# A change to a kernel

A Trainium2 kernel in raw Bass. Each change is traced through the code before it is run; then its result is given, and at the end why.

## The inputs

From the reference program:

~~~python
D_MODEL = 2048
BATCH = 1
SEQ = 256
DEPTH = 1
DEC_BATCH = 8
DEC_SEQ = 8
PAST_LEN = 256
PAGE_SIZE = 128
HEAD_DIM = 128
NSA_HEADS = 8
NSA_KV_HEADS = 2
NSA_GROUP = NSA_HEADS // NSA_KV_HEADS
CMP_LEN = 32
CMP_STRIDE = 16
SEL_BLOCK = 64
SEL_TOP_N = 16
WINDOW = 512
FORCE_BONUS = 1.0e4
MOBA_HEADS = 4
MOBA_BLOCK = 256
MOBA_TOP_K = 3
MEM_HEADS = 4
N_MEM = 256
NSA_Q_BLOCK = 64
MOBA_Q_BLOCK = 32
NSA_WIDTH = NSA_HEADS * HEAD_DIM
NSA_KV_WIDTH = NSA_KV_HEADS * HEAD_DIM
MOBA_WIDTH = MOBA_HEADS * HEAD_DIM
MEM_WIDTH = MEM_HEADS * HEAD_DIM
N_BRANCH = 3
IN_SPLITS = (NSA_WIDTH, 2 * NSA_KV_WIDTH, 2 * NSA_KV_WIDTH, 2 * NSA_KV_WIDTH, 3 * NSA_HEADS, NSA_WIDTH,
             MOBA_WIDTH, 2 * MOBA_WIDTH, MOBA_WIDTH, MEM_WIDTH, MEM_WIDTH, N_BRANCH * D_MODEL)
IN_WIDTH = sum(IN_SPLITS)
RMS_EPS = 1e-6
NEG_INF = -1e30
kernel_name = 'hybrid_nsa_moba_memory_step'
_drawn_inputs = setup_inputs
def setup_inputs(seed: int = 0) -> dict:
    key = jax.random.key(seed)
    ks = jax.random.split(key, 24)
    f32 = jnp.float32
    n_pages = PAST_LEN // PAGE_SIZE
    n_pool = (5 * DEC_BATCH * n_pages + 3) // 4
    win_rows = min(WINDOW, PAST_LEN)
    def nrm(k, shape, scale):
        return jax.random.normal(k, shape, f32) * scale
    page_table = jax.random.permutation(ks[0], n_pool)[:DEC_BATCH * n_pages].reshape(DEC_BATCH, n_pages).astype(jnp.int32)
    return {
        'x_prompt': nrm(ks[1], (BATCH, SEQ, D_MODEL), 1.0),
        'x_sample': nrm(ks[2], (DEC_BATCH, DEC_SEQ, D_MODEL), 1.0),
        'cache_cmp_kv': nrm(ks[3], (DEPTH, n_pool, PAGE_SIZE, 2, NSA_KV_HEADS, HEAD_DIM), 1.0),
        'cache_sel_kv': nrm(ks[4], (DEPTH, n_pool, PAGE_SIZE, 2, NSA_KV_HEADS, HEAD_DIM), 1.0),
        'cache_moba_kv': nrm(ks[5], (DEPTH, n_pool, PAGE_SIZE, 2, MOBA_HEADS, HEAD_DIM), 1.0),
        'cache_win_kv': nrm(ks[6], (DEPTH, DEC_BATCH, win_rows, 2, NSA_KV_HEADS, HEAD_DIM), 1.0),
        'cache_mem_kv': nrm(ks[7], (DEPTH, DEC_BATCH, N_MEM, 2, MEM_HEADS, HEAD_DIM), 1.0),
        'page_table': page_table,
        'mem_prompt': nrm(ks[8], (BATCH, N_MEM, D_MODEL), 1.0),
        'norm_g': 1.0 + nrm(ks[9], (DEPTH, D_MODEL), 0.1),
        'w_in': nrm(ks[10], (DEPTH, D_MODEL, IN_WIDTH), D_MODEL ** -0.5),
        'phi_pos': nrm(ks[11], (DEPTH, 2, CMP_LEN, HEAD_DIM), 0.1),
        'phi_w1': nrm(ks[12], (DEPTH, 2, CMP_LEN, HEAD_DIM, HEAD_DIM), (CMP_LEN * HEAD_DIM) ** -0.5),
        'phi_w2': nrm(ks[13], (DEPTH, 2, HEAD_DIM, HEAD_DIM), HEAD_DIM ** -0.5),
        'mem_norm_g': 1.0 + nrm(ks[14], (DEPTH, D_MODEL), 0.1),
        'w_mem_kv': nrm(ks[15], (DEPTH, D_MODEL, 2 * MEM_WIDTH), D_MODEL ** -0.5),
        'w_br_nsa': nrm(ks[16], (DEPTH, NSA_WIDTH, D_MODEL), NSA_WIDTH ** -0.5),
        'w_br_moba': nrm(ks[17], (DEPTH, MOBA_WIDTH, D_MODEL), MOBA_WIDTH ** -0.5),
        'w_br_mem': nrm(ks[18], (DEPTH, MEM_WIDTH, D_MODEL), MEM_WIDTH ** -0.5),
        'w_out': nrm(ks[19], (DEPTH, D_MODEL, D_MODEL), D_MODEL ** -0.5),
        'final_norm_g': 1.0 + nrm(ks[20], (D_MODEL,), 0.1),
    }
def setup_inputs(seed=0):
    import zlib
    import numpy as np
    out = dict(_drawn_inputs(seed))
    spreads = {}
    factors = {'phi_pos': 5.805}
    for name, (base, spread) in spreads.items():
        noise = np.random.default_rng([zlib.crc32(name.encode()), seed]).standard_normal(out[name].shape)
        drawn = base * np.exp(spread * noise) if base else spread * noise
        out[name] = jnp.asarray(drawn.astype(out[name].dtype))
    for name, factor in factors.items():
        out[name] = (out[name] * factor).astype(out[name].dtype)
    return out
~~~

## The kernel

This version passes the check below. Parts that the changes do not touch are left out, as marked.

~~~python
import numpy as np
import concourse.bass as bass
from concourse import mybir
from contextlib import ExitStack
P = 128
D_MODEL, SEQ, DEC_BATCH, DEC_SEQ, PAST, PAGE = 2048, 256, 8, 8, 256, 128
HD, NSA_H, GROUPS, MOBA_H, MEM_H, N_MEM = 128, 8, 2, 4, 4, 256
REP = NSA_H // GROUPS
CMP_LEN, CMP_STRIDE = 32, 16
N_CMP = SEQ // CMP_STRIDE - 1
EPS = 1e-6
NEG = -1e30
KB = D_MODEL // P
N_SMP = DEC_BATCH * DEC_SEQ
TOK = SEQ + N_SMP
HEADS = NSA_H + MOBA_H + MEM_H
PAGES = PAST // PAGE
KEYS_S = PAST + DEC_SEQ
# ... lines 19 to 24 left out
NGP = 32
# ... lines 26 to 34 left out
AX = mybir.AxisListType.X
class Chain:
# ... lines 37 to 50 left out
    def link(self, ins):
        self.wait(self.add(ins))
    def settle(self):
        self.n, self.at = self.n + self.at, 0
def build(nc, A):
    ctx = ExitStack()
    with ctx:
        def sem(name):
            return ctx.enter_context(nc.semaphore(name))
        BASE = 16512
        LIMIT = 229344
        ctx.enter_context(nc.sbuf_tensor("arena", [P, (LIMIT - BASE) // 4 - 64], f32))
        top = [BASE]
# ... lines 64 to 67 left out
        def fixed(name, shape, dt=f32):
            t = at(name, shape, dt, top[0])
            top[0] += -(-4 * int(np.prod(shape[1:])) // 32) * 32
            return t
# ... lines 72 to 76 left out
        ident = fixed("ident", [P, P])
# ... lines 78 to 85 left out
        gate_smp = fixed("gate_smp", [P, DEC_BATCH])
        gate_smpc = fixed("gate_smpc", [64, DEC_BATCH])
# ... lines 88 to 90 left out
        nmx = fixed("nmx", [P, 8])
        sums = fixed("sums", [P, 8])
        rsc = fixed("rsc", [P, 8])
# ... lines 94 to 97 left out
        q_smp = fixed("q_smp", [P, DEC_BATCH, HEADS, DEC_SEQ])
        k_smp = fixed("k_smp", [P, 8, N_SMP])
        F = top[0]
        Z_, O_, Q_, K_, V_, G_ = F, F + 20480, F + 40960, F + 61440, F + 81920, F + 94208
# ... lines 102 to 127 left out
        o_t = at("o_t", [P, HEADS, TOK], f32, O_)
# ... lines 129 to 133 left out
        top[0] = K_
        p_sel = fixed("p_sel", [P, 384])
        p_win = fixed("p_win", [P, 384])
        p_x = fixed("p_x", [P, 2, SEQ])
        assert top[0] <= K_ + 4 * 4 * TOK
        top[0] = G_ + 4608
        pt_ab = fixed("pt_ab", [P, 2, 512])
        pt_x = fixed("pt_x", [P, 2, SEQ])
        vc_g = fixed("vc_g", [P, P])
# ... lines 143 to 152 stand in the diff
        assert top[0] <= V_
        top[0] = V_
        vs_sel = fixed("vs_sel", [P, 2, 2 * P])
        vs_win = fixed("vs_win", [P, 2, 2 * P])
        vs_moba = fixed("vs_moba", [P, 2, 4 * P])
        vs_mem = fixed("vs_mem", [P, 2, 4 * P])
# ... lines 159 to 172 stand in the diff
        assert top[0] <= F
        top[0] = K_ + 40960
        bt = fixed("bt", [P, 3, TOK])
        top[0] = Z_
# ... lines 177 to 184 left out
        W, (S0, S1, S2, P0, P1, OB) = bank[:2], bank[2:]
        gate_dram = nc.dram_tensor("gate_scratch", [N_SMP, NG], f32, kind="Internal").ap()
        vc_dram = nc.dram_tensor("vc_scratch", [2 * DEC_BATCH * N_CMP, P], f32, kind="Internal").ap()
        vnew_dram = nc.dram_tensor("vnew_scratch", [N_SMP, 8 * P], f32, kind="Internal").ap()
# ... lines 189 to 205 left out
        (b_staged, kt_in, vs_in, bs_ready, vcs_ready, vcs_copied, vcs_wr, bmax_rdy, bexp_done, bp_ready, bpt_ready, bpt_copied, brow_ready,
         brow_copied, bo_ready, bo_copied, pad_zero, new_zero, pc_zero, pb_zero, bias_in) = [
            sem(n) for n in ("b_staged kt_in vs_in bs_ready vcs_ready vcs_copied vcs_wr bmax_rdy bexp_done bp_ready bpt_ready bpt_copied "
# ... lines 209 to 212 left out
        dve_chain = sem("dve_chain")
# ... lines 214 to 227 left out
        def high_blocks(q0, q1, half):
            return by_position(c_hi, q0, q1, half)
        def cross_rows(i, q):
            flat = p_x[:].rearrange("p q n -> p (q n)")
# ... lines 232 to 237 stand in the diff
                sp.wait_ge(lo_ready[u], j + 1)
                sp.dma_start(raw[:, u, :, :].rearrange("p k c -> p (k c)"),
                             A["stream"][bass.ds(j * 2 + u, 1), :, :].rearrange("a p c -> p (a c)")
                             ).then_inc(raw_ready[u], 16)
            def weight_tiles(j0, j1):
                with sp.Fori(j0, j1) as j:
                    for u in range(2):
                        weight_tile(u, j)
            def memory_rows(n):
                sp.dma_start(m_t[:, 4 * n:4 * n + 4, :], A["m_t"][:, 4 * n:4 * n + 4, :]).then_inc(m_in[n], 16)
# ... lines 248 to 254 left out
            for u in range(2):
                sp.sem_inc(raw_ready[u], 16)
            for n, (k0, k1) in enumerate(HEAD):
                sp.dma_start(raw[:, 0, k0:k1, :].rearrange("p k c -> p (k c)"), A["stream"][0, :, k0 * P:k1 * P]).then_inc(raw0_in[n], 16)
                if n:
                    sp.dma_start(x_t[:, (k0 + k1) // 2:k1, :], A["x_t"][:, (k0 + k1) // 2:k1, :]).then_inc(x_in[n], 16)
# ... lines 261 to 263 left out
            sp.wait_ge(mm_done[0], 2)
# ... lines 265 to 270 left out
            for u in range(2):
                sp.wait_ge(mm_done[u], J_MEM + 5)
            sp.wait_ge(pages_in, 16)
# ... lines 274 to 279 left out
            sp.wait_ge(lo_ready[1], J_V + 1)
            for n in range(4):
                sp.dma_start(raw[:, 1, 4 * n:4 * n + 4, :].rearrange("p k c -> p (k c)"),
                             A["stream"][2 * J_V + 1, :, 4 * n * P:(4 * n + 4) * P]).then_inc(v_raw_in[n], 16)
            sp.sem_inc(raw_ready[1], 16)
            weight_tiles(J_V + 1, J_Z + 1)
            weight_tile(0, J_Z + 1)
            def load_keys(b):
                for n in range(PAGES):
# ... lines 289 to 295 stand in the diff
            def load_values(b):
                for n in range(PAGES):
                    page = page_of(b, n)
                    sp.dma_start(vs_sel[:, n, :], A["sel_v"][bass.ds(page, 1)].rearrange("a p c -> p (a c)")).then_inc(vs_in, 16)
# ... lines 300 to 306 stand in the diff
                weight_tile(1, J_Z + i + 1)
                if i == NSA_H - 1:
# ... lines 309 to 315 stand in the diff
                    sp.wait_ge(s_ready, 3 * NSA_H)
                    sp.wait_ge(kv_out, 32)
# ... lines 318 to 324 stand in the diff
                if b + 1 < DEC_BATCH:
                    sp.wait_ge(brow_ready, b + 1)
# ... lines 327 to 333 stand in the diff
            for n, (h, k0, k1) in enumerate(OUT_PARTS):
                sp.wait_ge(y_rdy, n + 1)
                sp.dma_start(A["y_out"][h, :, k0:k1, :], y_out[:, h, k0:k1, :]).then_inc(y_wr, 16)
            sp.wait_ge(y_wr, 16 * len(OUT_PARTS))
        @block.gpsimd
        def _(pool):
# ... lines 340 to 346 left out
            for dst, name in ((w_phi2, "phi_w2"), (dist, "dist"), (mask_cmp, "mask_cmp"),
                              (vis_cmp, "vis_cmp"), (slopes, "slopes"), (ident, "ident")):
                pool.dma_start(dst[:], A[name]).then_inc(consts_in, 16)
# ... lines 350 to 353 left out
            for k in range(3):
                for h in range(NSA_H):
                    if k == 0:
                        dst = gate_smpc[h * DEC_SEQ:(h + 1) * DEC_SEQ, :]
                    else:
                        r0 = (k - 1) * 64 + h * DEC_SEQ
                        dst = gate_smp[r0:r0 + DEC_SEQ, :]
                    with nc.allow_non_contiguous_dma(reason="few gates"):
                        pool.dma_start(dst, src[k, h]).then_inc(gate_rd, 16)
# ... lines 363 to 367 left out
            pool.dma_start(A["mem_out"][0:4].rearrange("t p c -> p t c"), kv_t[:, 12:16, 0:N_MEM]).then_inc(kv_out, 16)
# ... lines 369 to 375 left out
                pool.wait_ge(v_out[u], 48)
            nc.gpsimd.tensor_copy(q_smp[:].rearrange("p b h t -> p h b t"), q_t[:, :, SEQ:TOK].rearrange("p h (b t) -> p h b t", t=DEC_SEQ)).then_inc(smp_saved, 1)
            nc.gpsimd.tensor_copy(k_smp[:], kv_t[:, 4:12, SEQ:TOK]).then_inc(smp_saved, 1)
# ... lines 379 to 399 stand in the diff
            for u in range(2):
                pool.wait_ge(mm_done[u], J_OUT + 1)
            pool.dma_start(y_t[:], A["x_t"]).then_inc(y_in, 16)
# ... lines 403 to 415 left out
        def _(act):
            def split_hi(u, j):
                act.wait_ge(raw_ready[u], j * 16 + 16)
                act.wait_ge(mm_done[u], j + 1)
                nc.scalar.activation(w_hi[:, u], raw[:, u], ACT.Copy).then_inc(hi_ready[u], 1)
# ... lines 421 to 426 left out
            def high_part(hi, x, gain, k0, k1, done):
                for kb in range(k0, k1):
                    nc.scalar.activation(hi[:, kb, :], x[:, kb, :], ACT.Identity, scale=gains[:, gain, kb:kb + 1]).then_inc(done, 1)
# ... lines 430 to 434 left out
            def first_high(n):
                act.wait_ge(raw1_in[n], 16)
                nc.scalar.activation(w_hi[:, 1, 4 * n:4 * n + 4], raw[:, 1, 4 * n:4 * n + 4], ACT.Copy).then_inc(hi1_rdy, 1)
# ... lines 438 to 468 left out
            nc.scalar.activation(inv_m[:], rt[:, 0, 0:N_MEM], ACT.Sqrt).then_inc(rms_r, 1)
# ... lines 470 to 472 left out
            nc.scalar.activation(gate_rows[:], P0[:, 0:384].rearrange("p (n c) -> p n c", c=P)[:, :, 0:NG],
                                 ACT.Tanh, scale=0.5).then_inc(g_tanh, 1)
# ... lines 475 to 491 left out
            for n in range(2):
                nc.scalar.activation(mem_rows[:, n, :], (S2, OB)[n][:], ACT.Copy, scale=st[:, 10 + n:11 + n]).then_inc(v_rows_rdy, 2)
# ... lines 494 to 500 left out
            def cmp_high(c, q0, q1, half=None):
                src, dst = raw_blocks(c, q0, q1, half), high_blocks(q0, q1, half)
                nc.scalar.activation(dst, src, ACT.Copy).then_inc(c_hi_rdy, 1)
# ... lines 504 to 513 left out
            def hidden_tanh(c):
                act.wait_ge(hid_x, c + 1)
                nc.scalar.activation(he[:, c, 0:270], hx[:, c, 0:270], ACT.Tanh, scale=0.5).then_inc(hid_e, 1)
# ... lines 517 to 529 left out
            for n in range(4):
                act.wait_ge(v_raw_in[n], 16)
                nc.scalar.activation(w_hi[:, 1, 4 * n:4 * n + 4], raw[:, 1, 4 * n:4 * n + 4], ACT.Copy).then_inc(v_hi_rdy, 1)
            act.sem_inc(hi_ready[1], 1)
            act.wait_ge(vcs_ready, 1)
            nc.scalar.activation(vc_rows[0:DEC_BATCH * N_CMP].rearrange("p n e -> p (n e)"), S0[0:DEC_BATCH * N_CMP, 0:2 * P], ACT.Copy).then_inc(vcs_copied, 1)
            act.wait_ge(vcs_copied, 1)
            for n in range(2):
                act.dma_start(vc_dram[n * DEC_BATCH * N_CMP:(n + 1) * DEC_BATCH * N_CMP, :], vc_rows[0:DEC_BATCH * N_CMP, n, :]).then_inc(vcs_wr, 16)
# ... lines 539 to 543 left out
            def softmax_rows(p, n, bias):
                nc.scalar.activation(p, p, ACT.Exp, bias=bias, accum_out=sums[:, n:n + 1]).then_inc(exp_done, 1)
            with act.Fori(0, 3) as k:
                value_pair(k)
            def prompt_exps(i):
# ... lines 549 to 552 left out
                softmax_rows(p_sel[:, 0:128], 2, nmx[:, 2:3])
                softmax_rows(p_sel[:, 128:384], 3, nmx[:, 3:4])
                act.wait_ge(max_rdy, i * 4 + 3)
                softmax_rows(p_win[:, 0:128], 4, nmx[:, 4:5])
                softmax_rows(p_win[:, 128:384], 5, nmx[:, 5:6])
                act.wait_ge(max_rdy, i * 4 + 4)
# ... lines 559 to 572 stand in the diff
                if i + u:
                    act.wait_ge(z_done, i * 2 + u)
                nc.scalar.activation(z_tmp[:], z_t[:, i * 2 + u, :], ACT.Tanh, scale=0.5).then_inc(z_tanh, 1)
            prompt_exps(0)
# ... lines 577 to 579 left out
            for i in range(NSA_H):
                act.wait_ge(pt_ready, i * 3 + 2)
                nc.scalar.activation(pt_ab[:, 1, :], P1[:], ACT.Copy).then_inc(pt_win_copied, 1)
# ... lines 583 to 585 left out
                nc.scalar.activation(o_t[:, i + NSA_H, 0:SEQ], OB[:, SEQ:2 * SEQ], ACT.Copy).then_inc(o_copied, 1)
# ... lines 587 to 591 left out
            def gate0_tile(u, b):
                split_hi(u, b + (J_G0 + 1))
                act.wait_ge(w_free[u], b + (J_G0 + 2))
                nc.scalar.activation(g0_t[:, b * 2 + u, :], g0_t[:, b * 2 + u, :], ACT.Tanh, scale=0.5).then_inc(g0_rdy, 1)
            for b in range(DEC_BATCH):
                gate0_tile(0, b)
                if b + 1 < DEC_BATCH:
# ... lines 599 to 606 stand in the diff
                    act.wait_ge(oz_rdy, h + 1)
                    nc.scalar.activation(oz_hi[:, h, :], oz[:, h % 2, :], ACT.Copy).then_inc(oz_hi_rdy, 1)
            oz_high(0, 4)
            for k in range(KB // 2):
                for br in range(2):
                    for u in range(2):
                        split_hi(u, k * 3 + (J_MRG + br + 1))
                        act.wait_ge(w_free[u], k * 3 + (J_MRG + br + 2))
                        nc.scalar.activation(g12[:, u, br, :], g12[:, u, br, :], ACT.Tanh, scale=0.5).then_inc(g12_rdy[u], 1)
                        if k == 0 and br * 2 + u < 3:
                            oz_high(4 + 4 * (br * 2 + u), 8 + 4 * (br * 2 + u))
                for u in range(2):
                    split_hi(u, k * 3 + (J_MRG + 3))
                    act.wait_ge(mrg_rdy, k * 2 + u + 1)
                    nc.scalar.activation(mrg_hi[:, k * 2 + u, :], bt[:, 0, :], ACT.Copy).then_inc(mrg_hi_rdy, 1)
            def gained_block(kb):
                act.wait_ge(w_free[kb % 2], kb // 2 + (J_OUT + 2))
                nc.scalar.activation(y_out[:, :, kb, :], y_t[:, kb, :].rearrange("p (h c) -> p h c", h=2), ACT.Copy,
                                     scale=gains[:, 2, kb:kb + 1]).then_inc(y_gained, 1)
            def gained_half(u, h):
                kb = KB - 2 + u
                act.wait_ge(y_put, 2 * h + u + 1)
                nc.scalar.activation(y_out[:, h, kb, :], y_t[:, kb, h * HALF:(h + 1) * HALF], ACT.Copy, scale=gains[:, 2, kb:kb + 1]).then_inc(y_gained, 1)
# ... lines 630 to 647 left out
        def _(dve):
            ch = Chain(dve, dve_chain)
# ... lines 650 to 674 left out
            def key_tile(n, bk, j):
                dve.wait_ge(mm_done[n % 2], j + 2)
                nc.vector.tensor_tensor(kv_t[:, 4 + n, :], bk[:, 0:TOK], inv[:], ALU.mult).then_inc(w_free[n % 2], 1)
# ... lines 678 to 776 left out
            for k in range(2):
                for u in range(2):
# ... lines 779 to 781 left out
                    rows = kv_t[:, 2 * k + u, 0:SEQ].rearrange("p (g n s) -> p g s n", g=PAGES, s=CMP_STRIDE)
# ... lines 783 to 790 left out
            def cmp_low(c, q0, q1, count, half=None):
                src, high, dst = raw_blocks(c, q0, q1, half), high_blocks(q0, q1, half), low_blocks(c, q0, q1, half)
# ... lines 793 to 803 left out
            def hidden_in(c):
                first, second = ((S0, P0), (S1, P1))[c]
                rows = hx[:, c, 0:270].rearrange("p (q n) -> p q n", n=N_CMP)
# ... lines 807 to 809 left out
                nc.vector.scalar_tensor_tensor(rows, second[:, 0:288].rearrange("p (q n) -> p q n", n=CMP_STRIDE)[:, :, 1:CMP_STRIDE],
                                               st[:, c:c + 1], rows, ALU.add, ALU.add).then_inc(hid_x, 1)
# ... lines 812 to 838 left out
            nc.vector.tensor_copy(kc[:].rearrange("p s n -> p (s n)"), S2[:, 0:270]).then_inc(kc_rdy, 1)
            dve.wait_ge(kv_out, 32)
            dve.wait_ge(smp_saved, 2)
            for g in range(GROUPS):
                own = S2[:, (2 * DEC_BATCH + g) * N_CMP:(2 * DEC_BATCH + g + 1) * N_CMP]
                nc.vector.tensor_copy(kv_t[:, 3 + g, TOK - N_CMP:TOK], own)
                nc.vector.tensor_copy(kv_t[:, 4 + g, SEQ:SEQ + N_CMP], own).then_inc(kc_rdy, 1)
            def prompt_softmax(i):
# ... lines 847 to 851 left out
                nc.vector.reduce_max(nmx[:, 0:2], p_c[:, :, 0:N_CMP], AX, negate=True).then_inc(max_rdy, 1)
                ch.link(nc.vector.scalar_tensor_tensor(p_sel[:], dist[:, 128:512], slope, S0[:, N_CMP:384 + N_CMP], ALU.mult, ALU.add))
                nc.vector.reduce_max(nmx[:, 2:3], p_sel[:, 0:128], AX, negate=True)
                nc.vector.reduce_max(nmx[:, 3:4], p_sel[:, 128:384], AX, negate=True).then_inc(max_rdy, 1)
# ... lines 856 to 858 left out
                nc.vector.reduce_max(nmx[:, 5:6], p_win[:, 128:384], AX, negate=True).then_inc(max_rdy, 1)
                if i % REP == 0:
                    nc.vector.tensor_copy(vc_g[0:N_CMP, :], S1[0:N_CMP, 384:512]).then_inc(vc_rdy, 1)
                dve.wait_ge(s_ready, i * 3 + 3)
                if i < MOBA_H:
# ... lines 864 to 866 left out
                    nc.vector.reduce_max(nmx[:, 7:8], cross_rows(i, 1), AX, negate=True).then_inc(max_rdy, 1)
                else:
# ... lines 869 to 871 left out
                    nc.vector.reduce_max(nmx[:, 6:8], p_x[:], AX, negate=True).then_inc(max_rdy, 1)
# ... lines 873 to 882 left out
                scale_p(p_win[:, 128:384], 5, 1, 2).then_inc(p_ready, 1)
                dve.wait_ge(exp_done, i * 8 + 8)
                ch.link(nc.vector.reciprocal(rsc[:, 6:8], sums[:, 6:8]))
# ... lines 886 to 913 stand in the diff
            dve.wait_ge(kv_out, 32)
            dve.wait_ge(hid_rdy, 2)
            nc.vector.memset(vc_g[:], 0.0).then_inc(pc_zero, 1)
# ... lines 917 to 934 left out
            for i in range(NSA_H):
                dve.wait_ge(pt_ready, i * 3 + 1)
                nc.vector.tensor_copy(pt_ab[:, 0, :], P0[:]).then_inc(pt_copied, 1)
                dve.wait_ge(pt_ready, i * 3 + 3)
                cols = 384 if i < MOBA_H else 512
                nc.vector.tensor_copy(pt_x[:].rearrange("p n q -> p (n q)")[:, 0:cols], S2[:, 0:cols]).then_inc(pt_copied, 1)
                z_scaled(0, i)
                if i + 1 < NSA_H:
                    prompt_softmax(i + 1)
# ... lines 944 to 952 stand in the diff
                z_gated(1, i)
            def gate0_scaled(u, b):
                dve.wait_ge(mm_done[u], b + (J_G0 + 2))
# ... lines 956 to 970 stand in the diff
                dve.wait_ge(bo_ready, b + 1)
                dve.wait_ge(bo_copied, 3 * b + 2)
                nc.vector.tensor_tensor(o_t[:, 0:NSA_H, SEQ + b * DEC_SEQ:SEQ + (b + 1) * DEC_SEQ],
                                        OB[:, 0:64].rearrange("p (h t) -> p h t", t=DEC_SEQ),
                                        o_win[:].rearrange("p (h t) -> p h t", t=DEC_SEQ), ALU.add).then_inc(bo_copied, 1)
# ... lines 976 to 988 left out
            dve.wait_ge(o_copied, NSA_H)
            dve.wait_ge(bo_copied, 3 * DEC_BATCH)
# ... lines 991 to 1029 left out
            def half_added(u, h):
                slot = y_t[:, KB - 2 + u, h * HALF:(h + 1) * HALF]
                bk = ((P0, P1), (S2, OB))[h][u]
# ... lines 1033 to 1095 left out
        def _(pe):
# ... lines 1097 to 1168 left out
            for t in range(4):
                u, j = t % 2, J_MEM + 2 + t // 2
                pe.wait_ge(lo_ready[u], j + 2)
                for i in range(4):
                    kb = 4 * t + i
                    high, low = (w[:, u, 4 * i:4 * i + 4, :].rearrange("p k c -> p (k c)") for w in (w_hi, w_lo))
                    for n in range(2):
                        out, rows = (S2, OB)[n], slice(n * P, (n + 1) * P)
# ... lines 1177 to 1213 left out
            def first_value_pair():
                part(0, J_V, h_hi, h_lo, TOK, ALL)
                pe.wait_ge(hid_rdy, 2)
                for n in range(2):
                    rows = hid[:, 1, n * DEC_BATCH * N_CMP:(n + 1) * DEC_BATCH * N_CMP]
# ... lines 1219 to 1273 left out
            def prompt_values(i):
# ... lines 1275 to 1287 left out
                if i < MOBA_H:
                    flat = pt_x[:].rearrange("p n q -> p (n q)")
                    nc.tensor.matmul(OB[:, SEQ:2 * SEQ], v_rows[:, 0, (i + 4) * P:(i + 5) * P], flat[:, 0:SEQ], start=True, stop=False)
                    mm = nc.tensor.matmul(OB[:, SEQ + P:2 * SEQ], v_rows[:, 1, (i + 4) * P:(i + 5) * P], flat[:, SEQ:384],
                                          start=False, stop=True)
                else:
                    for kb in range(2):
                        mm = nc.tensor.matmul(OB[:, SEQ:2 * SEQ], v_rows[:, kb, (i + 4) * P:(i + 5) * P], pt_x[:, kb, :],
# ... lines 1296 to 1302 stand in the diff
                                     kc[:, b * 2 + g, :], start=True, stop=True)
                for n in range(4):
                    g = n % 2
                    mm = nc.tensor.matmul(S0[32 * n:32 * n + 32, 0:KEYS_S], q_smp[:, b, REP * g:REP * g + REP, :].rearrange("p h t -> p (h t)"), kt_nsa[:, n, :],
# ... lines 1307 to 1353 stand in the diff
            with pe.Fori(1, 3) as k:
                value_pair(k)
            pe.wait_ge(kc_rdy, 3)
# ... lines 1357 to 1452 left out
def kernel(**inputs):
# ... lines 1454 to 1482 left out
    mask_cmp = np.zeros((P, 2, CMP_STRIDE), np.float32)
    mask_cmp[:, :, :N_CMP] = np.where(seen, 0.0, NEG).reshape(2, P, N_CMP).transpose(1, 0, 2)
    vis = np.repeat(seen.any(1).astype(np.float32).reshape(2, P).T[:, :, None], NSA_H, 2)
    s_nsa = 2.0 ** (-8.0 * np.arange(1, NSA_H + 1) / NSA_H)
    s_moba = 2.0 ** (-8.0 * np.arange(1, MOBA_H + 1) / MOBA_H)
    slopes = np.tile(np.concatenate([s_nsa, s_moba, np.zeros(4)]).astype(np.float32), (P, 1))
# ... lines 1489 to 1496 stand in the diff
    w_gn = np.zeros((P, KB, NGP), np.float32)
    w_gn[:, :, :NG] = w_in[:, W_GN:W_GN + NG].reshape(KB, P, NG).transpose(1, 0, 2)
    pos = np.zeros((P, 2, PAST), np.float32)
    pos[:, :, :CMP_LEN] = a["phi_pos"][0].transpose(2, 0, 1)
    host = {
        "w_gn": w_gn, "fold": np.tile(np.eye(NGP, dtype=np.float32), (P // NGP, 1)),
# ... lines 1503 to 1508 left out
        "phi_pos": pos.reshape(P, 2, PAGES, PAGE // CMP_STRIDE, CMP_STRIDE).swapaxes(3, 4).reshape(P, 2, PAST),
        "cmp_pages": cmp_c.transpose(0, 2, 4, 3, 1).reshape(n_pool, 2, HD, GROUPS, PAGE // CMP_STRIDE, CMP_STRIDE
                                                            ).swapaxes(4, 5).reshape(n_pool, 2, HD, GROUPS, PAGE),
        "sel_k": keys_t(sel_c[:, :, 0]), "sel_v": sel_c[:, :, 1].reshape(n_pool, PAGE, -1),
        "moba_k": keys_t(moba_c[:, :, 0]), "moba_v": moba_c[:, :, 1].reshape(n_pool, PAGE, -1),
        "win_k": keys_t(win_c[:, :, 0]), "win_v": win_c[:, :, 1].reshape(DEC_BATCH, 2, P, -1),
# ... lines 1515 to 1521 stand in the diff
    A, arrays = {"n_pool": n_pool}, {}
    for name, v in host.items():
        arrays["in_" + name] = np.ascontiguousarray(v)
        A[name] = nc.dram_tensor("in_" + name, v.shape, mybir.dt.from_np(v.dtype), kind="ExternalInput").ap()
# ... lines 1526 to 1543 left out
    return tuple(np.ascontiguousarray(v) for v in out)
~~~

## The check

Each version is built for the chip and then run in the instruction-level simulator with its race detector on. The run must end, and the outputs must be finite and agree with the reference within bounds. A version can fail by a data race, a semaphore race, a deadlock, NaN or inf, wrong values, a read of memory that it has not written, or a refusal by the build. The simulator fills memory that was never written with NaN and refuses most reads of bytes that still belong to an earlier tile.

## Change 1, to the kernel above

~~~diff
--- before.py
+++ after.py
@@ -143,10 +143,8 @@
         z_tmp = fixed("z_tmp", [P, TOK])
         p_c = at("p_c", [P, 2, P], f32, Z_ + 15 * 4 * TOK)
         top[0] = K_
-        pb_nsa = fixed("pb_nsa", [P, 3 * P])
-        pb_moba = fixed("pb_moba", [P, 3 * P])
-        pb_mem = fixed("pb_mem", [P, N_MEM])
-        o_rows = fixed("o_rows", [P, 3, P])
+        pb = fixed("pb", [P, 5 * P])
+        o_rows = fixed("o_rows", [P, 2, P])
         kt_nsa = fixed("kt_nsa", [P, 4, KEYS_S])
         kt_moba = fixed("kt_moba", [P, 4, KEYS_S])
         kt_mem = fixed("kt_mem", [P, 4, N_MEM])
@@ -159,14 +157,15 @@
         assert top[0] <= G_
         top[0] = G_
         bias_nsa = fixed("bias_nsa", [P, KEYS_S])
-        bias_moba = fixed("bias_moba", [P, KEYS_S])
+        bias_x = fixed("bias_x", [P, KEYS_S])
         qb_pad = fixed("qb_pad", [P, 8, 32])
         o_win = fixed("o_win", [P, 64])
         ptb_mem = fixed("ptb_mem", [P, 2, P])
         assert top[0] <= G_ + 4608
         top[0] = G_ + 4608
         vs_new = fixed("vs_new", [P, 8 * P])
-        ptb = [fixed(f"ptb{n}", [P, 3, P]) for n in range(2)]
+        ptb_nsa = fixed("ptb_nsa", [P, 3, P])
+        ptb_moba = fixed("ptb_moba", [P, 2, P])
         top[0] = used_up
         oz = fixed("oz", [P, 2, TOK])
         g12 = fixed("g12", [P, 2, 2, TOK])
@@ -232,6 +231,9 @@
             if i >= MOBA_H:
                 return p_x[:, q, :]
             return flat[:, P:3 * P] if q else flat[:, 0:P]
+        pb_past = pb[:, 0:KEYS_S]
+        pb_cmp = pb[0:64, 288:288 + N_CMP]
+        pb_x = pb[:, 3 * P - DEC_SEQ:5 * P]
         @block.sync
         def _(sp):
             def weight_tile(u, j):
@@ -289,7 +291,7 @@
                     page = page_of(b, n)
                     sp.dma_start(kt_nsa[:, 0:2, n * PAGE:(n + 1) * PAGE],
                                  A["sel_k"][bass.ds(page, 1)].rearrange("a p g r -> p (a g) r")).then_inc(kt_in, 16)
-                    sp.dma_start(kt_moba[:, :, n * PAGE:(n + 1) * PAGE],
+                    sp.dma_start(kt_moba[:, :, DEC_SEQ + n * PAGE:DEC_SEQ + (n + 1) * PAGE],
                                  A["moba_k"][bass.ds(page, 1)].rearrange("a p g r -> p (a g) r")).then_inc(kt_in, 16)
                 sp.dma_start(kt_nsa[:, 2:4, 0:PAST], A["win_k"][b]).then_inc(kt_in, 16)
                 sp.dma_start(kt_mem[:], A["mem_k"][b]).then_inc(kt_in, 16)
@@ -300,7 +302,8 @@
                     sp.dma_start(vs_moba[:, n, :], A["moba_v"][bass.ds(page, 1)].rearrange("a p c -> p (a c)")).then_inc(vs_in, 16)
                 sp.dma_start(vs_win[:], A["win_v"][b].rearrange("n p c -> p n c")).then_inc(vs_in, 16)
                 sp.dma_start(vs_mem[:], A["mem_v"][b].rearrange("n p c -> p n c")).then_inc(vs_in, 16)
-                sp.dma_start(vs_new[0:DEC_SEQ, :], vnew_dram[b * DEC_SEQ:(b + 1) * DEC_SEQ, :]).then_inc(vs_in, 16)
+                for rows, cols in ((slice(0, DEC_SEQ), slice(0, 4 * P)), (slice(P - DEC_SEQ, P), slice(4 * P, 8 * P))):
+                    sp.dma_start(vs_new[rows, cols], vnew_dram[b * DEC_SEQ:(b + 1) * DEC_SEQ, cols]).then_inc(vs_in, 16)
                 sp.dma_start(vs_new[32:32 + N_CMP, 0:2 * P].rearrange("n (g e) -> n g e", g=GROUPS),
                              vc_dram[2 * b * N_CMP:2 * (b + 1) * N_CMP, :].rearrange("(g n) e -> n g e", g=GROUPS)).then_inc(vs_in, 16)
             for i in range(NSA_H):
@@ -309,7 +312,7 @@
                     sp.wait_ge(o_ready, NSA_H)
                     sp.wait_ge(vnew_wr, 16)
                     sp.wait_ge(vcs_wr, 32)
-                    sp.wait_ge(new_zero, 1)
+                    sp.wait_ge(new_zero, 3)
                     load_values(0)
                 weight_tile(0, J_Z + i + 2)
                 if i == NSA_H - 2:
@@ -318,7 +321,7 @@
                     sp.wait_ge(smp_saved, 2)
                     load_keys(0)
                 if i == NSA_H - 1:
-                    sp.wait_ge(bs_ready, 3)
+                    sp.wait_ge(bs_ready, 2)
                     load_keys(1)
             for b in range(DEC_BATCH):
                 weight_tile(1, J_G0 + b + 1)
@@ -327,7 +330,7 @@
                     load_values(b + 1)
                 weight_tile(0, J_G0 + b + 2)
                 if b + 2 < DEC_BATCH:
-                    sp.wait_ge(bs_ready, 3 * (b + 2))
+                    sp.wait_ge(bs_ready, 2 * (b + 2))
                     load_keys(b + 2)
             weight_tile(1, J_MRG + 1)
             weight_tiles(J_MRG + 2, J_END)
@@ -379,21 +382,24 @@
             pool.wait_ge(v_rows_rdy, 12 + 2)
             pool.dma_start(vnew_dram, v_new[64:P].rearrange("p t d -> p (t d)")).then_inc(vnew_wr, 16)
             pool.wait_ge(vnew_wr, 16)
-            for dst, name in ((bias_nsa, "bias_nsa"), (bias_moba, "bias_moba")):
+            for dst, name in ((bias_nsa, "bias_nsa"), (bias_x, "bias_x")):
                 pool.dma_start(dst[:], A[name]).then_inc(bias_in, 16)
             nc.gpsimd.memset(qb_pad[:], 0.0).then_inc(pad_zero, 1)
             pool.wait_ge(pad_zero, 1)
             pool.wait_ge(s_ready, 3 * NSA_H)
             for b in range(DEC_BATCH):
                 if b:
-                    pool.wait_ge(bs_ready, 3 * b)
+                    pool.wait_ge(bs_ready, 2 * b)
                 cols = slice(b * DEC_SEQ, (b + 1) * DEC_SEQ)
                 nc.gpsimd.tensor_copy(kt_nsa[:, :, PAST:KEYS_S], k_smp[:, 0:4, cols]).then_inc(b_staged, 1)
-                nc.gpsimd.tensor_copy(kt_moba[:, :, PAST:KEYS_S], k_smp[:, 4:8, cols]).then_inc(b_staged, 1)
-                nc.gpsimd.tensor_copy(qb_pad[:, :, 0:DEC_SEQ], q_smp[:, b, NSA_H:HEADS, :]).then_inc(b_staged, 1)
+                nc.gpsimd.tensor_copy(kt_moba[:, :, 0:DEC_SEQ], k_smp[:, 4:8, cols]).then_inc(b_staged, 1)
+                nc.gpsimd.tensor_copy(qb_pad[:, 0:MOBA_H, 0:DEC_SEQ], q_smp[:, b, NSA_H:NSA_H + MOBA_H, :]).then_inc(b_staged, 1)
+                nc.gpsimd.tensor_copy(qb_pad[:, MOBA_H:, DEC_SEQ:2 * DEC_SEQ], q_smp[:, b, NSA_H + MOBA_H:HEADS, :]).then_inc(b_staged, 1)
                 if b == 0:
                     pool.wait_ge(o_ready, NSA_H)
                     nc.gpsimd.memset(vs_new[:], 0.0).then_inc(new_zero, 1)
+                    nc.gpsimd.memset(ptb_moba[:], 0.0).then_inc(new_zero, 1)
+                    nc.gpsimd.memset(ptb_mem[:], 0.0).then_inc(new_zero, 1)
             for n in range(DEC_BATCH):
                 pool.wait_ge(mm_done[1], J_MRG + 2 * n + 2)
                 pool.dma_start(A["win_old"][n], A["cache_win"][n]).then_inc(win_wr, 16)
@@ -559,14 +565,12 @@
                 for q in range(2):
                     softmax_rows(cross_rows(i, q), 6 + q, nmx[:, 6 + q:7 + q])
             def sample_exps(b):
-                act.wait_ge(bmax_rdy, b * 3 + 1)
-                nc.scalar.activation(pb_nsa[:, 0:KEYS_S], pb_nsa[:, 0:KEYS_S], ACT.Exp, bias=nmx[:, 0:1], accum_out=sums[:, 0:1]).then_inc(bexp_done, 1)
-                nc.scalar.activation(pb_nsa[0:64, 288:288 + N_CMP], S0[0:64, 272:272 + N_CMP], ACT.Exp, bias=nmx[0:64, 1:2],
+                act.wait_ge(bmax_rdy, b * 2 + 1)
+                nc.scalar.activation(pb_past, pb_past, ACT.Exp, bias=nmx[:, 0:1], accum_out=sums[:, 0:1]).then_inc(bexp_done, 1)
+                nc.scalar.activation(pb_cmp, S0[0:64, 272:272 + N_CMP], ACT.Exp, bias=nmx[0:64, 1:2],
                                      accum_out=sums[0:64, 1:2]).then_inc(bexp_done, 1)
-                act.wait_ge(bmax_rdy, b * 3 + 2)
-                nc.scalar.activation(pb_moba[:, 0:KEYS_S], pb_moba[:, 0:KEYS_S], ACT.Exp, bias=nmx[:, 2:3], accum_out=sums[:, 2:3]).then_inc(bexp_done, 1)
-                act.wait_ge(bmax_rdy, b * 3 + 3)
-                nc.scalar.activation(pb_mem[:], S2[:, 0:N_MEM], ACT.Exp, bias=nmx[:, 3:4], accum_out=sums[:, 3:4]).then_inc(bexp_done, 1)
+                act.wait_ge(bmax_rdy, b * 2 + 2)
+                nc.scalar.activation(pb_x, pb_x, ACT.Exp, bias=nmx[:, 2:3], accum_out=sums[:, 2:3]).then_inc(bexp_done, 1)
             def z_tanh_tile(u, i):
                 split_hi(u, i + (J_Z + 1))
                 act.wait_ge(z_rdy, i * 2 + u + 1)
@@ -599,8 +603,8 @@
                     sample_exps(b + 1)
                 act.wait_ge(bo_ready, b + 1)
                 nc.scalar.activation(o_win[:], OB[:, 64:P], ACT.Copy).then_inc(bo_copied, 1)
-                nc.scalar.activation(o_t[:, NSA_H:HEADS, SEQ + b * DEC_SEQ:SEQ + (b + 1) * DEC_SEQ],
-                                     OB[:, P:3 * P].rearrange("p (h t) -> p h t", t=32)[:, :, 0:DEC_SEQ], ACT.Copy).then_inc(bo_copied, 1)
+                nc.scalar.activation(o_t[:, NSA_H:HEADS, SEQ + b * DEC_SEQ:SEQ + (b + 1) * DEC_SEQ].rearrange("p (q h) t -> p q h t", q=2),
+                                     OB[:, P:2 * P].rearrange("p (h q t) -> p q h t", q=4, t=DEC_SEQ)[:, 0:2], ACT.Copy).then_inc(bo_copied, 1)
                 gate0_tile(1, b)
             def oz_high(h0, h1):
                 for h in range(h0, h1):
@@ -886,28 +890,23 @@
                 nc.vector.tensor_scalar_mul(cross_rows(i, 0), cross_rows(i, 0), rsc[:, 6:7])
                 nc.vector.tensor_scalar_mul(cross_rows(i, 1), cross_rows(i, 1), rsc[:, 7:8]).then_inc(p_ready, 1)
             def sample_softmax(b):
-                dve.wait_ge(bs_ready, b * 3 + 1)
+                dve.wait_ge(bs_ready, b * 2 + 1)
                 nc.vector.reduce_max(nmx[0:64, 1:2], S0[0:64, 272:272 + N_CMP], AX, negate=True)
-                ch.link(nc.vector.tensor_tensor_reduce(out=pb_nsa[:, 0:KEYS_S], in0=S0[:, 0:KEYS_S], in1=bias_nsa[:], scale=1.0,
+                ch.link(nc.vector.tensor_tensor_reduce(out=pb_past, in0=S0[:, 0:KEYS_S], in1=bias_nsa[:], scale=1.0,
                                                        scalar=NEG, op0=ALU.add, op1=ALU.max, accum_out=st[:, 2:3]))
                 nc.vector.tensor_scalar_mul(nmx[:, 0:1], st[:, 2:3], -1.0).then_inc(bmax_rdy, 1)
-                dve.wait_ge(bs_ready, b * 3 + 2)
-                ch.link(nc.vector.tensor_tensor_reduce(out=pb_moba[:, 0:KEYS_S], in0=S1[:, 0:KEYS_S], in1=bias_moba[:], scale=1.0,
+                dve.wait_ge(bs_ready, b * 2 + 2)
+                ch.link(nc.vector.tensor_tensor_reduce(out=pb_x, in0=S1[:, 0:KEYS_S], in1=bias_x[:], scale=1.0,
                                                        scalar=NEG, op0=ALU.add, op1=ALU.max, accum_out=st[:, 3:4]))
                 nc.vector.tensor_scalar_mul(nmx[:, 2:3], st[:, 3:4], -1.0).then_inc(bmax_rdy, 1)
-                dve.wait_ge(bs_ready, b * 3 + 3)
-                nc.vector.reduce_max(nmx[:, 3:4], S2[:, 0:N_MEM], AX, negate=True).then_inc(bmax_rdy, 1)
-                dve.wait_ge(bexp_done, b * 4 + 2)
+                dve.wait_ge(bexp_done, b * 3 + 2)
                 nc.vector.reciprocal(rsc[:, 0:1], sums[:, 0:1])
                 ch.link(nc.vector.reciprocal(rsc[0:64, 1:2], sums[0:64, 1:2]))
-                nc.vector.tensor_scalar(pb_nsa[:, 0:KEYS_S], pb_nsa[:, 0:KEYS_S], rsc[:, 0:1], gate_smp[:, b:b + 1], ALU.mult, ALU.mult)
-                nc.vector.tensor_scalar(pb_nsa[0:64, 288:288 + N_CMP], pb_nsa[0:64, 288:288 + N_CMP], rsc[0:64, 1:2], gate_smpc[:, b:b + 1],
-                                        ALU.mult, ALU.mult).then_inc(bp_ready, 1)
-                dve.wait_ge(bexp_done, b * 4 + 4)
-                nc.vector.reciprocal(rsc[:, 2:3], sums[:, 2:3])
-                ch.link(nc.vector.reciprocal(rsc[:, 3:4], sums[:, 3:4]))
-                nc.vector.tensor_scalar_mul(pb_moba[:, 0:KEYS_S], pb_moba[:, 0:KEYS_S], rsc[:, 2:3]).then_inc(bp_ready, 1)
-                nc.vector.tensor_scalar_mul(pb_mem[:], pb_mem[:], rsc[:, 3:4]).then_inc(bp_ready, 1)
+                nc.vector.tensor_scalar(pb_past, pb_past, rsc[:, 0:1], gate_smp[:, b:b + 1], ALU.mult, ALU.mult)
+                nc.vector.tensor_scalar(pb_cmp, pb_cmp, rsc[0:64, 1:2], gate_smpc[:, b:b + 1], ALU.mult, ALU.mult).then_inc(bp_ready, 1)
+                dve.wait_ge(bexp_done, b * 3 + 3)
+                ch.link(nc.vector.reciprocal(rsc[:, 2:3], sums[:, 2:3]))
+                nc.vector.tensor_scalar_mul(pb_x, pb_x, rsc[:, 2:3]).then_inc(bp_ready, 1)
             with dve.Fori(0, 3) as k:
                 for u in range(2):
                     value_tile(u, k + J_V, k + 2, TOK, inv)
@@ -944,9 +943,8 @@
                 else:
                     dve.wait_ge(bias_in, 32)
                     dve.wait_ge(gate_rd, 24 * 16)
-                    nc.vector.memset(pb_nsa[:, KEYS_S:3 * P], 0.0).then_inc(pb_zero, 1)
-                    nc.vector.memset(pb_moba[:, KEYS_S:3 * P], 0.0).then_inc(pb_zero, 1)
-                    dve.wait_ge(pb_zero, 2)
+                    nc.vector.memset(pb[:, KEYS_S:3 * P - DEC_SEQ], 0.0).then_inc(pb_zero, 1)
+                    dve.wait_ge(pb_zero, 1)
                     sample_softmax(0)
                 z_gated(0, i)
                 z_scaled(1, i)
@@ -956,15 +954,17 @@
                 nc.vector.tensor_tensor(g0_t[:, b * 2 + u, :], W[u][:, 0:TOK], inv[:], ALU.mult).then_inc(w_free[u], 1)
             dve.wait_ge(z_done, HEADS)
             for b in range(DEC_BATCH):
-                dve.wait_ge(bpt_ready, b * 3 + 1)
-                nc.vector.tensor_copy(ptb[0][:].rearrange("p n c -> p (n c)"), P0[:, 0:384]).then_inc(bpt_copied, 1)
-                dve.wait_ge(bpt_ready, b * 3 + 2)
-                nc.vector.tensor_copy(ptb[1][:].rearrange("p n c -> p (n c)"), P1[:, 0:384]).then_inc(bpt_copied, 1)
-                dve.wait_ge(bpt_ready, b * 3 + 3)
-                nc.vector.tensor_copy(ptb_mem[:].rearrange("p n c -> p (n c)"), S2[:, 0:256]).then_inc(bpt_copied, 1)
+                dve.wait_ge(bpt_ready, b * 2 + 1)
+                if b == 0:
+                    dve.wait_ge(new_zero, 3)
+                for t, c in ((ptb_moba, 0), (ptb_mem, DEC_SEQ)):
+                    nc.vector.tensor_copy(t[:].rearrange("p m (h t) -> p (m h) t", t=32)[:, :, c:c + DEC_SEQ],
+                                          P1[:, 0:2 * P].rearrange("p (m t) -> p m t", t=32)[:, :, c:c + DEC_SEQ]).then_inc(bpt_copied, 1)
+                dve.wait_ge(bpt_ready, b * 2 + 2)
+                nc.vector.tensor_copy(ptb_nsa[:].rearrange("p n c -> p (n c)"), P0[:, 0:3 * P]).then_inc(bpt_copied, 1)
                 gate0_scaled(0, b)
                 dve.wait_ge(brow_ready, b + 1)
-                nc.vector.tensor_copy(o_rows[:].rearrange("p n c -> p (n c)"), OB[:, 0:384]).then_inc(brow_copied, 1)
+                nc.vector.tensor_copy(o_rows[:].rearrange("p n c -> p (n c)"), OB[:, 0:2 * P]).then_inc(brow_copied, 1)
                 split_lo(0, b + (J_G0 + 1))
                 if b + 1 < DEC_BATCH:
                     sample_softmax(b + 1)
@@ -1296,7 +1296,7 @@
                                               start=(kb == 0), stop=(kb == 1))
                 mm.then_inc(o_ready, 1)
             def sample_scores(b):
-                pe.wait_ge(b_staged, b * 3 + 3)
+                pe.wait_ge(b_staged, b * 4 + 4)
                 pe.wait_ge(kt_in, b * 96 + 96)
                 for g in range(GROUPS):
                     nc.tensor.matmul(S0[32 * g:32 * g + 32, 272:272 + N_CMP], q_smp[:, b, REP * g:REP * g + REP, :].rearrange("p h t -> p (h t)"),
@@ -1307,47 +1307,44 @@
                                           start=True, stop=True)
                 mm.then_inc(bs_ready, 1)
                 for h in range(MOBA_H):
-                    mm = nc.tensor.matmul(S1[32 * h:32 * h + 32, 0:KEYS_S], qb_pad[:, h, :], kt_moba[:, h, :], start=True, stop=True)
-                mm.then_inc(bs_ready, 1)
+                    nc.tensor.matmul(S1[32 * h:32 * h + 32, 0:KEYS_S], qb_pad[:, h, :], kt_moba[:, h, :], start=True, stop=False)
                 for h in range(MEM_H):
-                    mm = nc.tensor.matmul(S2[32 * h:32 * h + 32, 0:N_MEM], qb_pad[:, MOBA_H + h, :], kt_mem[:, h, :], start=True, stop=True)
+                    mm = nc.tensor.matmul(S1[32 * h:32 * h + 32, DEC_SEQ:KEYS_S], qb_pad[:, MOBA_H + h, :], kt_mem[:, h, :], start=False, stop=True)
                 mm.then_inc(bs_ready, 1)
             def sample_turn(b):
-                for n, (bk, p) in enumerate(((P0, pb_nsa), (P1, pb_moba), (S2, pb_mem))):
-                    pe.wait_ge(bp_ready, b * 3 + (n + 1))
-                    for m in range(3 if n < 2 else 2):
-                        mm = nc.tensor.transpose(bk[:, m * P:(m + 1) * P], p[:, m * P:(m + 1) * P], ident[:])
-                    mm.then_inc(bpt_ready, 1)
+                pe.wait_ge(bp_ready, b * 2 + 1)
+                for m in range(2):
+                    nc.tensor.transpose(P0[:, m * P:(m + 1) * P], pb[:, m * P:(m + 1) * P], ident[:])
+                pe.wait_ge(bp_ready, b * 2 + 2)
+                for m in range(2):
+                    mm = nc.tensor.transpose(P1[:, m * P:(m + 1) * P], pb[:, (3 + m) * P:(4 + m) * P], ident[:])
+                mm.then_inc(bpt_ready, 1)
+                nc.tensor.transpose(P0[:, 2 * P:3 * P], pb[:, 2 * P:3 * P], ident[:]).then_inc(bpt_ready, 1)
             def sample_values(b):
                 pe.wait_ge(bpt_copied, b * 3 + 3)
-                pe.wait_ge(vs_in, b * 128 + 128)
+                pe.wait_ge(vs_in, b * 144 + 144)
                 if b == 0:
                     pe.wait_ge(o_copied, NSA_H)
                 pe.wait_ge(bo_copied, 3 * b)
+                quarter = [slice(32 * n, 32 * n + 32) for n in range(4)]
                 for m in range(3):
-                    for n in range(4):
+                    for n, r in enumerate(quarter):
                         vs = (vs_sel, vs_win)[n // 2]
-                        r = slice(32 * n, 32 * n + 32)
+                        values = vs[:, m, n % 2 * P:n % 2 * P + P] if m < 2 else vs_new[:, n * P:(n + 1) * P]
+                        nc.tensor.matmul(OB[r, 0:P], ptb_nsa[:, m, r], values, start=(m == 0), stop=(m == 2))
+                for m in range(3):
+                    for n, r in enumerate(quarter):
                         if m < 2:
-                            nc.tensor.matmul(OB[r, 0:P], ptb[0][:, m, r], vs[:, m, n % 2 * P:n % 2 * P + P], start=(m == 0), stop=False)
+                            nc.tensor.matmul(OB[r, P:2 * P], ptb_moba[:, m, r], vs_moba[:, m, n * P:(n + 1) * P], start=(m == 0), stop=False)
                         else:
-                            nc.tensor.matmul(OB[r, 0:P], ptb[0][:, 2, r], vs_new[:, n * P:(n + 1) * P], start=False, stop=True)
-                for m in range(3):
-                    for n in range(4):
-                        r = slice(32 * n, 32 * n + 32)
-                        if m < 2:
-                            nc.tensor.matmul(OB[r, P:2 * P], ptb[1][:, m, r], vs_moba[:, m, n * P:(n + 1) * P], start=(m == 0), stop=False)
-                        else:
-                            nc.tensor.matmul(OB[r, P:2 * P], ptb[1][:, 2, r], vs_new[:, (4 + n) * P:(5 + n) * P], start=False, stop=True)
+                            nc.tensor.matmul(OB[r, P:2 * P], ptb_nsa[:, 2, r], vs_new[:, (4 + n) * P:(5 + n) * P], start=False, stop=False)
                 for m in range(2):
-                    for n in range(4):
-                        r = slice(32 * n, 32 * n + 32)
-                        mm = nc.tensor.matmul(OB[r, 2 * P:3 * P], ptb_mem[:, m, r], vs_mem[:, m, n * P:(n + 1) * P],
-                                              start=(m == 0), stop=(m == 1))
+                    for n, r in enumerate(quarter):
+                        mm = nc.tensor.matmul(OB[r, P:2 * P], ptb_mem[:, m, r], vs_mem[:, m, n * P:(n + 1) * P], start=False, stop=(m == 1))
                 mm.then_inc(brow_ready, 1)
             def sample_columns(b):
                 pe.wait_ge(brow_copied, b + 1)
-                for m in range(3):
+                for m in range(2):
                     mm = nc.tensor.transpose(OB[:, m * P:(m + 1) * P], o_rows[:, m, :], ident[:])
                 mm.then_inc(bo_ready, 1)
             first_value_pair()
@@ -1489,8 +1486,9 @@
     t, s = np.arange(DEC_SEQ)[:, None] + PAST, np.arange(KEYS_S)[None, :]
     d_smp = np.where(s <= t, s - t, NEG)
     bias_nsa = np.tile((s_nsa[:, None, None] * d_smp).reshape(64, KEYS_S), (2, 1)).astype(np.float32)
-    bias_moba = np.zeros((MOBA_H, 32, KEYS_S), np.float32)
-    bias_moba[:, :DEC_SEQ] = s_moba[:, None, None] * d_smp
+    bias_x = np.zeros((MOBA_H, 32, KEYS_S), np.float32)
+    bias_x[:, :DEC_SEQ] = s_moba[:, None, None] * np.concatenate([d_smp[:, PAST:], d_smp[:, :PAST]], 1)
+    bias_x[:, DEC_SEQ:2 * DEC_SEQ, :DEC_SEQ] = NEG
     cmp_c, sel_c, moba_c = a["cache_cmp_kv"][0], a["cache_sel_kv"][0], a["cache_moba_kv"][0]
     win_c, mem_c = a["cache_win_kv"][0], a["cache_mem_kv"][0]
     x = np.concatenate([a["x_prompt"].reshape(SEQ, D_MODEL), a["x_sample"].reshape(N_SMP, D_MODEL)], 0)
@@ -1515,7 +1513,7 @@
         "mem_k": keys_t(mem_c[:, :, 0]), "mem_v": mem_c[:, :, 1].reshape(DEC_BATCH, 2, P, -1),
         "cache_win": win_c.reshape(DEC_BATCH, PAST, -1),
         "dist": dist, "mask_cmp": mask_cmp, "vis_cmp": vis, "slopes": slopes,
-        "bias_nsa": bias_nsa, "bias_moba": bias_moba.reshape(P, KEYS_S), "ident": np.eye(P, dtype=np.float32),
+        "bias_nsa": bias_nsa, "bias_x": bias_x.reshape(P, KEYS_S), "ident": np.eye(P, dtype=np.float32),
     }
     out_shapes = {"y_out": (2, P, KB, HALF), "kv_out": (20, P, TOK), "mem_out": (4, P, N_MEM), "memv_out": (N_MEM, 4 * P), "win_old": (DEC_BATCH, PAST, 4 * HD)}
     nc = bacc.Bacc("TRN2", target_bir_lowering=False, num_devices=1)
~~~

### Trace

1. Hunks in the diff's order.
- Layout at `K_`: `pb_nsa`, `pb_moba`, `pb_mem` become one `pb` [P,640]; `o_rows` shrinks to [P,2,P]; `kt_nsa`, `kt_moba`, `kt_mem` follow and so move.
- `G_` region: `bias_x` renamed; `ptb` becomes `ptb_nsa` [P,3,P] and `ptb_moba` [P,2,P].
- Views `pb_past`, `pb_cmp`, `pb_x` added.
- SP: Moba pages go to columns 8:264 of `kt_moba`; `vs_new` takes two DMAs; waits on `new_zero` 3 and `bs_ready` 2 per sample.
- Pool: fourth `b_staged` copy, two more memsets on `new_zero`.
- ACT: three exps per sample; output copy reads OB columns 128:256.
- DVE: softmax on `pb_x`, one pad memset, partial copies into `ptb_moba` and `ptb_mem`, `o_rows` of 256 columns.
- PE: memory scores accumulate into S1; transposes use P0 and P1; all cross values go to OB columns 128:256.
- Host: `bias_x`.

2. Column map of `pb`. `pb_past` is 0:264, `pb_cmp` is rows 0:64 of 288:303, and `pb_x` is 376:640, 264 wide. The memset covers 264:376, so every column of block 2 (256:384) has a writer. After the transpose, partitions 0..7 hold the NSA new keys, 32..46 the compressed keys and 120..127 the Moba new keys. The `vs_new` DMAs put NSA rows at 0:8 and Moba rows at 120:128, each only in its own half of the columns. The memset before them zeroes the rest, and SP waits for `new_zero` 3. The shared block therefore multiplies foreign probabilities by zero.

3. Do memory and Moba scores mix in S1? `qb_pad[:, h]` is nonzero only in columns 0:8 and `qb_pad[:, 4+h]` only in 8:16, so quadrant rows 0..7 get Moba scores and 8..15 memory scores. `start=True` for head h clears bits only in quadrant h of the bank, as the Trainium skill's PSUM page states, and sets them on columns 0:264; the later `start=False` write to 8:264 adds. Memory rows in columns 0:8 score 0 and get NEG from `bias_x[:, 8:16, :8]`, hence exp 0. Padding rows 16..31 stay finite. The Moba bias puts `d_smp[:, PAST:]` first, matching the key order.

4. Counts.
- `bs_ready`: 2 per sample in PE; the waits are 2b+1, 2b+2, 2b and 2(b+2). They agree.
- `bexp_done`: 3 per sample, waits 3b+2 and 3b+3.
- `bp_ready` and `bpt_ready`: 2 each.
- `bpt_copied`: two copies in the inner loop plus one, 3 per sample, and PE waits 3b+3.
- `vs_in`: 2+2+1+1+2+1 = 9 DMAs, 144.
- `b_staged`: 4, waited as 4b+4. `kt_in` still has 6 DMAs, 96.
- `bo_copied` is still 3.

5. Values and output. In `OB[r, P:2P]` the first `ptb_moba` matmul starts the quadrant and the block-2 and memory matmuls accumulate. `ptb_moba` columns outside 0:8 and `ptb_mem` columns outside 8:16 are zero from the Pool memsets. DVE waits for `new_zero` 3 at b = 0. After the transpose, column 32h + 8q + t matches `"p (h q t) -> p q h t"` with q limited to 2. The PE order within each quadrant is sound.

6. P0 receives blocks 0 and 1 after `bp_ready` 2b+1 and block 2 only after 2b+2, which also covers `pb_x` columns 376:384. DVE copies P1 after `bpt_ready` 2b+1, while PE may still write P0: a different bank. The P0 copy comes after 2b+2. No collision there.

7. Now the bytes at `K_`. Who else uses them? An earlier block sets `top[0] = K_` and places `p_sel` at 0..1536, `p_win` at 1536..3072 and `p_x` [P,2,256] at 3072..5120, with the assert at 16*320 = 5120. The old sample layout was 1536+1536+1024+1536 = 5632, so `kt_nsa` began past `p_x`. The new layout is `pb` 2560 plus `o_rows` 1024 = 3584. `kt_nsa` (4*264*4 = 4224 bytes) now covers 3584..7808 and overlaps `p_x` in 3584..5120.

8. Is the first write into `kt_nsa` after the last use of `p_x`? Pool does `pool.wait_ge(s_ready, 3 * NSA_H)`, then at b = 0 `tensor_copy(kt_nsa[:, :, PAST:KEYS_S], ...)`. Plane 0 of that copy writes 3584+1024 = 4608..4640, which is `p_x[:, 1, 128:136]`. `s_ready` 24 says only that PE has finished the scores of head 7. In `prompt_softmax(7)` DVE itself waits `s_ready, i * 3 + 3` = 24 before it fills `p_x` for head 7 (i is at least `MOBA_H`, so all of `p_x`). It then takes the maximum, ACT exponentiates in place, DVE scales, and PE transposes. Pool and DVE are released by the same value, and nothing orders the copy against these accesses. The `o_ready` wait stands after the copies, inside `if b == 0`, too late to help.

9. The SP side. At i = 6 SP waits `s_ready` 24, `kv_out` 32 and `smp_saved` 2, then `load_keys(0)` writes `kt_nsa[:, 0:2, 0:256]`: 3584..4608 and 4640..5664. The preceding `weight_tile(0, J_Z + 8)` waits only on `lo_ready[0]`, the splitting of a weight tile. The place of `split_lo` in the z loop is left out; even if it followed `prompt_softmax(7)` on DVE, it would not cover PE's transposes of `p_x`. The Pool copy has no such wait at all.

10. The pb memset over `p_sel`/`p_win` bytes is different: DVE reaches it at i = 7 after `pt_ready` 24, when all prompt transposes are done. That one is ordered, which shows the guard `kt_nsa` lacks.

11. Weighing: the arithmetic of the merged softmax holds, and the counters agree. The overlap of `kt_nsa` with live `p_x` is unordered on every schedule, and corrupted probabilities or keys would be its later consequence. The forecast is that the race detector reports Pool's copy or SP's key load against the head 7 accesses to `p_x` before any output is compared.

Verdict before the run: it fails with a data race (chance of passing: 4 in 100).

### Result

The version failed with a data race.

~~~text
RaceCondition: Single-core race (core 0)
WRITE(p_x_108) without proper synchronization with prior op WRITE(kt_nsa_116) which is Pool instruction #49, but this WRITE is only synchronized with Pool instructions through #44.
Prior Instruction I-1466 :  PL TensorCopy wait:S[s_ready]>=24 out=[dt.float32@kt_nsa_116_set+256:[[1056, 128], [264, 4], [1, 8]]] in=[dt.float32@k_smp_74_set:[[512, 128], [64, 4], [1, 8]]]  update:S[b_staged]++1
Current Instruction I-3449 : DVE TensorScalarPtr wait:S[s_ready]>=24 out=[dt.float32@p_x_108_set:[[512, 128], [1, 512]]] in=[dt.float32@dist_58_set:[[512, 128], [1, 512]], dt.float32@slopes_61_set+15:[[16, 128], [1, 1]], dt.float32@bank4_set:[[512, 128], [1, 512]]] op0=AluOpType.mult reverse0=False op1=AluOpType.add reverse1=False apply_transpose=False is_tensor_scalar_addr=False is_scalar_tensor_tensor=True is_tensor_tensor_scan=False negate_second_output=False  update:S[dve_chain]++1
~~~

## Trying a fix

Steps 7 and 8 found this fault. `kt_nsa_116` is Pool's `TensorCopy` output and `p_x_108` is DVE's head 7 output, both released at `s_ready` >= 24. One repair is to separate their bytes; restoring the old start of `kt_nsa` also clears SP's key load.

~~~diff
--- before.py
+++ after.py
@@ -146,4 +146,6 @@
         pb = fixed("pb", [P, 5 * P])
         o_rows = fixed("o_rows", [P, 2, P])
+        assert top[0] <= K_ + 5632
+        top[0] = K_ + 5632
         kt_nsa = fixed("kt_nsa", [P, 4, KEYS_S])
         kt_moba = fixed("kt_moba", [P, 4, KEYS_S])
~~~

`kt_nsa`, `kt_moba` and `kt_mem` return to their passing addresses: they start at `K_` + 5632, past `p_x`'s end at 5120, and end at 18176, inside the 20480 bytes before `V_`. `pb` and `o_rows` still share bytes with the prompt tiles, but are first written after `pt_ready` 24. The merged scores and counts were traced and hold. What remains is a left-out waiter or a fault in the new memsets that the race hid, which is the smaller weight. Chance of passing: 87 in 100.

The patched version passed the check.

The pass confirms that the overlap was the fault and that the merged counts hold under the check; the patched version was not run on a chip. The patch cures it and adds no wait. It gives up the 2048 bytes at 3584..5632 that the change freed before `kt_nsa`. A start at `K_` + 5120 would also clear `p_x`, untested. The forecast's weighing of left-out waiters was a guess.

## Why change 1 failed

The rule, from the message: accesses by two engines to the same bytes, at least one of them a write, need an ordering, and one shared threshold gives none. Before the change no such ordering was needed here, because the old tiles ahead of `kt_nsa` took 5632 bytes and kept it past `p_x`.

A chip would likely be harmed (not run): the Trainium skill's architecture page says engines run in parallel and unsynchronised access to the same memory is a real hazard.

The trace in hindsight. The forecast was right, and steps 7 and 8 decided it. Step 10 is false in "The pb memset over `p_sel`/`p_win` bytes": columns 264:376 are bytes 1056..1504, all in `p_sel`; its ordering by `pt_ready` 24 holds. Step 9 was hedged on the left-out place of `split_lo`. The SP key load into `p_x` that it describes was not reported by a run, and is absent from the patched version, where `kt_nsa` starts at 5632. The pass also supports steps 2 to 6 on merged scores, values and counters in the simulator.

To carry over. When tiles in a hand-placed region shrink, re-add the offsets of the tiles behind them and check each against the other phase's tiles on the same bytes. For a new overlap, require that each write of the later phase is ordered, directly or through other waits, after the earlier phase's last use of those bytes. An event that also releases the earlier phase's work does not give that order.
